# A change to a kernel

A Trainium2 kernel in raw Bass. Each change is traced through the code before it is run; then its result is given, and at the end why.

## The inputs

From the reference program:

~~~python
D_MODEL = 1024
BATCH = 1
SEQ = 256
DEPTH = 1
HEAD_DIM = 64
D_MIX = D_MODEL
MOBA_HEADS = (D_MIX // 2) // HEAD_DIM
NSA_HEADS = (D_MIX // 2) // HEAD_DIM
NSA_KV_GROUPS = 2
MOBA_BLOCK = 256
MOBA_TOPK = 3
MOBA_QCHUNK = 32
NSA_CMP_LEN = 32
NSA_CMP_STRIDE = 16
NSA_CMP_HIDDEN = 256
NSA_SLC_BLOCK = 64
NSA_SLC_TOPN = 16
NSA_WINDOW = 512
NSA_QCHUNK = 64
NSA_N_GATES = 3
REL_BUCKETS = 32
REL_MAX_EXACT = REL_BUCKETS // 2
REL_MAX_DIST = 128
N_BIAS_HEADS = MOBA_HEADS + NSA_HEADS
D_FF = 2816
RMS_EPS = 1e-6
PROJ_SIZES = (MOBA_HEADS * HEAD_DIM,) * 3 + (NSA_HEADS * HEAD_DIM,) + (NSA_KV_GROUPS * HEAD_DIM,) * 6 + (NSA_HEADS * NSA_N_GATES,)
D_IN_PROJ = sum(PROJ_SIZES)
PROJ_SPLITS = tuple(int(s) for s in np.cumsum(PROJ_SIZES)[:-1])
MIX_WIDTH = D_MODEL
PLE_DIM = 256
DA_WIDTH = MIX_WIDTH // 2
DA_HEADS = 4
DA_V_DIM = DA_WIDTH // DA_HEADS
DA_HEAD_DIM = DA_V_DIM // 2
ROT_DIM = DA_HEAD_DIM // 4
ROPE_THETA = 500000.0
Q_BLOCK = 128
HG_HEADS = 4
CHUNK = 64
def setup_inputs(seed=0):
    out = dict(first_inputs(seed))
    for name, value in second_inputs(seed + 1).items():
        if name != "x":
            out[name + "_2"] = value
    return out
def setup_inputs(seed=0):
    import zlib
    import numpy as np
    out = dict(_drawn_inputs(seed))
    spreads = {}
    factors = {'cmp_pos_k': 3.38,
     'lam_q1_2': 6.765,
     'lam_k1_2': 5.739,
     'lam_q2_2': 174.272,
     'hg_lb_gamma_2': 3.766,
     'hg_norm_g_2': 2.847,
     'ffn_conv_b_2': 6.377,
     'norm_ple_g_2': 21.254,
     'lam_k2_2': 64.0,
     'da_subln_g_2': 3.359,
     'norm_ffn_g_2': 2.862}
    for name, (base, spread) in spreads.items():
        noise = np.random.default_rng([zlib.crc32(name.encode()), seed]).standard_normal(out[name].shape)
        drawn = base * np.exp(spread * noise) if base else spread * noise
        out[name] = jnp.asarray(drawn.astype(out[name].dtype))
    for name, factor in factors.items():
        out[name] = (out[name] * factor).astype(out[name].dtype)
    return out
~~~

## The kernel

This version passes the check below. Parts that the changes do not touch are left out, as marked.

~~~python
import math
from contextlib import ExitStack
import numpy as np
import concourse.bass as bass
from concourse import mybir
F32 = mybir.dt.float32
F32R = mybir.dt.float32r
BF16 = mybir.dt.bfloat16
I32 = mybir.dt.int32
ALU = mybir.AluOpType
ACT = mybir.ActivationFunctionType
AX = mybir.AxisListType
P = 128
S = 256
M = S // P
D = 1024
KT = D // P
DFF = 2816
HID = 256
STEPS = DFF // HID
HD = 64
UNIT = 1024
RING = 6
# ... lines 24 to 50 left out
R_GAIN = 0
# ... lines 52 to 57 left out
C_ID = 0
C_LEVEL = C_ID + P
INNER = 5
NBLK = P // 4
C_OUTER = C_LEVEL + INNER * NBLK
C_BUCKET = C_OUTER + 2 * P
REV = 384
# ... lines 65 to 93 left out
def program(nc, t, out):
    ctx = ExitStack()
    with ctx:
        def sb(name, cols, dt=F32):
            return ctx.enter_context(nc.sbuf_tensor(name, [P, cols], dt))
        sems = {}
        def sem(name):
            if name not in sems:
                sems[name] = ctx.enter_context(nc.semaphore(name))
            return sems[name]
        raw = sb("w_raw", RING * UNIT)
        whi = sb("w_hi", RING * UNIT, F32R)
# ... lines 106 to 113 stand in the diff
        hb = sb("hb", M * 2 * HID)
        cv = sb("cv", 2 * S)
        junk = sb("junk", D, BF16)
        con = sb("con", C_ALL)
        cols_a = sb("cols_a", ROWS_A)
        cols_b = sb("cols_b", ROWS_B)
        gainb = sb("gainb", D)
        small = sb("small", 512)
        ARENA = 19800
        arena = sb("arena", ARENA)
        bank = [ctx.enter_context(nc.psum_tensor(f"bank{i}", [P, 512], F32)) for i in range(8)]
        def av(off, shape, p0=0, np_=P, tensor=arena, row=ARENA):
            n = 1
            for s_ in shape:
                n *= s_
            dims, step = [], n
            for s_ in shape:
                step //= s_
                dims.append([step, s_])
            return bass.AP(tensor=tensor[:].tensor, offset=p0 * row + off, ap=[[row, np_]] + dims)
        def raw_ap(tensor, row, off, dims, p0=0, np_=P):
            return bass.AP(tensor=tensor[:].tensor, offset=p0 * row + off, ap=[[row, np_]] + dims)
# ... lines 136 to 148 left out
        KC = a1.take(512)
        VC = a1.take(512)
# ... lines 151 to 177 left out
        QT0 = a2.take(1024)
        AT = a2.take(2048)
# ... lines 180 to 184 left out
        DE = a2.take(1024)
        DW = a2.take(512)
        ATN = a2.take(8 * NBLK)
# ... lines 188 to 194 stand in the diff
        lam_in = hb[:, 256:512]
        subln = hb[:, 768:896]
        posi = sb("posi", M, I32)
        SS, MS, RSTD = 0, 2, 4
        NM, DEN, RC, CF = 8, 160, 208, 256
        GATES = 32
# ... lines 201 to 209 left out
        ident = con[:, C_ID:C_ID + P]
        STG_AFTER = [2, 4, 4, 4, 6, 6, 8, 8, 10, 10]
        T_DEST = [KW, KC, VC, KS, QB, QB + 512, QA, QA + 512, KA, KA + 512]
        STG_FREE = {0: 0, 1: 1, 2: 4, 5: 6, 6: 8}
# ... lines 214 to 219 stand in the diff
            return bank[b][:, :].rearrange("p (k s) -> p k s", k=4)
        def dup(b, c0, n):
            return raw_ap(b, 512, c0, [[HD, n], [0, 2], [1, HD]])
        def head_of(a):
            if a >= 16:
                return a - 16, 0
            pair, r = divmod(a, 4)
            which, odd = divmod(r, 2)
            return 2 * pair + odd, which
# ... lines 229 to 302 left out
        X_ORDER = (0, 2, 1, 3)
        X_FIRST = ("x0_first", "x2_first")
        LANDED, TURNED, SCALED, ROUNDED, PARTED = 16, 17, 18, 19, 20
        W_LANDED, W_ROUNDED, W_PARTED = 32, 33, 34
        def x_half(c, h):
            m, n = divmod(X_ORDER[c], 2)
            return (x[:, m * D + n * 512 + h * S:m * D + n * 512 + (h + 1) * S],
                    t["x"][0, m * P:(m + 1) * P, n * 512 + h * S:n * 512 + (h + 1) * S])
# ... lines 311 to 317 stand in the diff
            def room(u):
                if u - RING in WHOLE:
                    sp.wait_ge(sem("w_used"), u - RING + 1)
                    return
                sp.wait_ge(*lo_ready(u - RING + 1))
            def dst(slot):
                return raw[:, slot * UNIT:(slot + 1) * UNIT]
            def load_cols(slot, w, k0, c0, width):
                for kk in range(2):
                    sp.dma_start(dst(slot)[:, kk * 512:kk * 512 + width],
                                 w[(k0 + kk) * P:(k0 + kk + 1) * P, c0:c0 + width]
                                 ).then_inc(sem(f"landed{slot}"), 16)
            def load_gu(slot, wg, wu, j, c0):
                for half, w in enumerate((wg, wu)):
                    sp.dma_start(dst(slot).rearrange("p (k n) -> p k n", k=2)[:, :, half * HID:(half + 1) * HID],
                                 w.rearrange("(k p) n -> p k n", p=P)[:, 2 * j:2 * j + 2, c0]
                                 ).then_inc(sem(f"landed{slot}"), 16)
# ... lines 335 to 338 left out
            def load_down(slot, w, r0):
                for n in range(2):
                    sp.dma_start(dst(slot)[:, n * 512:(n + 1) * 512], w[r0, n * 512:(n + 1) * 512]
                                 ).then_inc(sem(f"landed{slot}"), 16)
            def x_load(c):
                sp.dma_start(x_chunk(c), x_rows(c)).then_inc(sem(f"x_in{c}"), 16)
            def ffn(base, wg, wu, wd, first=False, ple=None):
                for j in range(4):
                    if base + j >= RING:
                        room(base + j)
                    if first and j == 0:
                        load_first(wg, wu, 0, "w_first")
                        to, of = x_half(0, 1)
                        sp.dma_start(to, of).then_inc(sem("x_in0"), 16)
# ... lines 353 to 358 left out
                if first:
                    for to, r0, nr, src in row_loads[:4]:
                        sp.dma_start(to[r0:r0 + nr, :], src).then_inc(sem("rows_act"), 16)
# ... lines 362 to 365 left out
                last = base + 6 * STEPS - 2
                if ple is not None:
                    room(U_PLES[0])
                    load_down(U_PLES[0] % RING, ple, slice(0, P))
                    last = U_LAST3
# ... lines 371 to 377 left out
            def step(base, wg, wu, wd, i, first=False):
                for j in range(6):
                    slot = (base + 4 + j) % RING
# ... lines 381 to 391 left out
            sp.dma_start(to, of).then_inc(sem("x0_first"), 16)
# ... lines 393 to 428 left out
        def _(pe):
# ... lines 430 to 435 left out
            def k_unit(slot, j, banks, w=512, at=None, tiles=range(M)):
                at = j if at is None else at
                wh = whi[:, slot * UNIT:(slot + 1) * UNIT].rearrange("p (k n) -> p k n", k=2)
                wl = wlo[:, slot * UNIT:(slot + 1) * UNIT].rearrange("p (k n) -> p k n", k=2)
                for m in tiles:
                    for kk in range(2):
                        k = 2 * at + kk
                        last = three(bank[banks[m]][:, 0:w], xT(xhi, k, m), xT(xlo, k, m),
                                     wh[:, kk, 0:w], wl[:, kk, 0:w], (j, kk) == (0, 0), (j, kk) == (3, 1))
                if M - 1 in tiles:
                    last.then_inc(sem("w_used"), 1)
            def turned_unit(slot, j, blocks=range(4)):
                wh = whi[:, slot * UNIT:(slot + 1) * UNIT].rearrange("p (k n) -> p k n", k=2)
                wl = wlo[:, slot * UNIT:(slot + 1) * UNIT].rearrange("p (k n) -> p k n", k=2)
                for kk in range(2):
                    k = 2 * j + kk
                    xh, xl = xhi[:, k * S:(k + 1) * S], xlo[:, k * S:(k + 1) * S]
                    for blk in blocks:
                        o = bank[blk // 2][:, (blk % 2) * S:(blk % 2 + 1) * S]
                        c = slice(blk * P, (blk + 1) * P)
                        pe.matmul(o, wh[:, kk, c], xh, start=(j, kk, blk % 2) == (0, 0, 0), stop=False)
                        pe.matmul(o, wh[:, kk, c], xl, start=False, stop=False)
# ... lines 458 to 463 stand in the diff
                for kk in range(2):
                    k = 2 * (at if x_at is None else x_at) + kk
                    mm = three(bank[bank_][:, :], xT(xh, k, m), xT(xl, k, m), wh[:, kk, :], wl[:, kk, :],
                               first and kk == 0, last_k and kk == 1)
                if m == M - 1:
                    mm.then_inc(sem("w_used"), 1)
            def tile_passes(u, banks, w=512, ready=None, nrm=None, between=None):
                for m in range(M):
                    for j in range(4):
# ... lines 473 to 476 left out
                        slot = (u + j) % RING
                        wh = whi[:, slot * UNIT:(slot + 1) * UNIT].rearrange("p (k n) -> p k n", k=2)
                        wl = wlo[:, slot * UNIT:(slot + 1) * UNIT].rearrange("p (k n) -> p k n", k=2)
                        for kk in range(2):
                            k = 2 * j + kk
                            last = three(bank[banks[m]][:, 0:w], xT(xhi, k, m), xT(xlo, k, m),
                                         wh[:, kk, 0:w], wl[:, kk, 0:w], (j, kk) == (0, 0), (j, kk) == (3, 1))
                        if m == M - 1:
                            last.then_inc(sem("w_used"), 1)
                        elif j == 3:
                            last.then_inc(sem("tile0_full"), 1)
# ... lines 488 to 491 left out
            def down_unit(slot, kt, first, stop=False):
                wh = whi[:, slot * UNIT:(slot + 1) * UNIT]
                wl = wlo[:, slot * UNIT:(slot + 1) * UNIT]
# ... lines 495 to 500 left out
                mm.then_inc(sem("w_used"), 1)
            def down_last(f, base, nxt):
# ... lines 503 to 505 left out
                for ch in range(4):
                    m, n = divmod(ch, 2)
                    for b in range(2):
                        if (ch, b) == (0, 1):
                            pe.wait_ge(sem("hlo_done"), STEPS * (f + 1))
                        o = ((u + b) % RING) * UNIT + n * 512
                        a = slice(b * S + m * P, b * S + (m + 1) * P)
                        mm = three(bank[2 + ch][:, :], hhi[:, a], hlo[:, a], whi[:, o:o + 512],
                                   wlo[:, o:o + 512], False, b == 1)
                    if ch < 3:
                        mm.then_inc(sem("acc_full"), 1)
                    else:
                        mm.then_inc(sem("w_used"), 2)
                    if ch >= 1:
                        norm_chunk(nxt, ch - 1)
            def turn(conv):
                for g in range(2 if conv else 1):
                    for kt in range(2):
                        for m in range(M):
                            src = hb[:, m * 512 + g * HID + kt * P:m * 512 + g * HID + (kt + 1) * P]
                            mm = pe.transpose(bank[6 + g][:, kt * S + m * P:kt * S + (m + 1) * P], src, ident)
                mm.then_inc(sem("t_full"), 1)
            def first_turn(c, h):
# ... lines 529 to 535 stand in the diff
                    for m in range(M):
                        if kk == 0:
                            pe.wait_ge(sem(X_FIRST[m]), PARTED)
                            pe.wait_ge(sem("w_first"), W_PARTED)
                        elif m == 0:
# ... lines 541 to 550 stand in the diff
                    if j != 3:
                        pe.wait_ge(sem("xlo_done"), 2 * (j // 2) + m + 1)
                    if m == 0:
                        pe.wait_ge(*lo_ready(j + 1))
                    wh = whi[:, j * UNIT:(j + 1) * UNIT].rearrange("p (k n) -> p k n", k=2)
                    wl = wlo[:, j * UNIT:(j + 1) * UNIT].rearrange("p (k n) -> p k n", k=2)
                    for kk in range(2):
                        k = 2 * j + kk
                        last = three(bank[m][:, :], xT(xhi, k, m), xT(xlo, k, m), wh[:, kk, :], wl[:, kk, :],
                                     k == 0, k == 7)
                    if m == 1:
                        last.then_inc(sem("w_used"), 1)
                    elif j == 3:
                        last.then_inc(sem("tile0_full"), 1)
                    if (m, j) == (0, 1):
                        norm_chunk(0, 3)
            def ffn(f, base):
                n0 = STEPS * f
                def gate_up_turn(i):
                    if not (isinstance(i, int) and i == 1 and f == 0):
                        pe.wait_ge(sem("hlo_done"), i + (n0 - 1))
                    turn(False)
                def gate_up_first(between):
                    for m in range(M):
                        pe.wait_ge(sem("h_done"), 2 * n0 + m + 1)
# ... lines 576 to 585 left out
                def gate_up(i):
                    for j in range(4):
                        pe.wait_ge(sem("lo_done"), i * 6 - lo_shift(base) + (base + 4 + j - 6 + 1))
                        if j == 0:
                            pe.wait_ge(sem("h_done"), i * 2 + 2 * n0)
# ... lines 591 to 593 left out
                def down(i, first=False, last=False):
                    for b in range(2):
                        if b == 0:
                            pe.wait_ge(sem("hlo_done"), i + n0)
                        if last and b == 1:
                            pe.wait_ge(sem("h_done"), 2 * n0 + 2 * STEPS)
# ... lines 600 to 602 left out
                if f > 0:
                    pe.wait_ge(sem("h_done"), 2 * n0)
# ... lines 605 to 630 left out
            def ple_unit(k):
# ... lines 632 to 634 left out
                for m in range(M):
                    for n in range(2):
                        c = slice(o + n * 512, o + (n + 1) * 512)
                        mm = three(bank[PLE_BANK[m, n]][:, :], xT(xhi, 4 + 2 * k + m, 1), xT(xlo, 4 + 2 * k + m, 1),
                                   whi[:, c], wlo[:, c], k == 0, k == 1)
                    if (k, m) == (1, 0):
                        norm_chunk(5, 3)
                mm.then_inc(sem("w_used"), 1)
            def ffn_conv(base):
                n0 = STEPS * 2
                def gate_up_first():
                    for half in range(2):
                        pe.wait_ge(sem("h_done"), 2 * n0 + half + 1)
                        for j in range(2):
                            if half == 0:
                                pe.wait_ge(*lo_ready(base + 4 + j + 1))
                            turned_unit((base + 4 + j) % RING, j, range(2 * half, 2 * half + 2))
                    pe.wait_ge(sem("hlo_done"), n0)
                    turn(True)
                    for j in range(2, 4):
                        pe.wait_ge(*lo_ready(base + 4 + j + 1))
                        turned_unit((base + 4 + j) % RING, j)
# ... lines 657 to 665 stand in the diff
                            pe.wait_ge(sem("hlo_done"), i + n0)
                        pe.wait_ge(sem("lo_done"), i * 6 - lo_shift(base) + (base + 4 + 4 + b - 6 + 1))
                        down_unit((base + 8 + b) % RING, b, first and b == 0)
                pe.wait_ge(sem("h_done"), 2 * n0)
                tile_passes(base, (0, 1), ready=16, nrm=4, between=lambda m, j: row_turn() if (m, j) == (1, 1) else None)
                pe.wait_ge(sem("row_done"), 1)
                gate_up_first()
                down(1, first=True)
# ... lines 674 to 679 stand in the diff
                pe.wait_ge(sem("h_done"), 2 * n0 + 2 * STEPS)
                pe.wait_ge(sem("p_turned"), 3)
                ple_unit(0)
                down_last(2, base, 5)
                ple_unit(1)
            def norm_chunk(n, c):
                m, h = divmod(X_ORDER[c] if n == 0 else c, 2)
                if n == 0:
                    pe.wait_ge(sem(f"x_in{X_ORDER[c]}"), 16)
# ... lines 689 to 692 left out
                for k in range(4):
                    mm = pe.transpose(bank[norm_bank(n, c)][:, k * P:(k + 1) * P],
                                      x[:, m * D + h * 512 + k * P:m * D + h * 512 + (k + 1) * P], ident)
                mm.then_inc(sem("nt_full"), 1)
# ... lines 697 to 701 left out
            def tgroup(g, src):
# ... lines 703 to 713 left out
                for q in range(2):
                    for m in range(M):
                        mm = pe.transpose(bank[2 + g % 2][:, q * S + m * P:q * S + (m + 1) * P], src(m, q), ident)
                mm.then_inc(sem("tg_full"), 1)
            def columns():
# ... lines 719 to 721 left out
                pe.transpose(bank[7][:, 0:ROWS_A], rows_a, ident[0:ROWS_A, 0:ROWS_A])
                pe.transpose(bank[7][:, P:P + ROWS_B], rows_b, ident[0:ROWS_B, 0:ROWS_B]).then_inc(sem("cols_full"), 1)
# ... lines 724 to 731 left out
            def warm(n):
                for _ in range(n):
                    pe.matmul(bank[0][:, :], zeros[:, 0:P], zeros[:, 0:512], start=True, stop=True)
            pe.wait_ge(sem("warm_in"), 1)
# ... lines 736 to 745 stand in the diff
                return av(STG + m * 768 + q * P, [P])
            def free01(n):
                pe.wait_ge(sem("pj_done"), 2 * n)
            def hid_unit(s_, j):
# ... lines 750 to 755 left out
                for kk in range(4):
                    c = (u % RING) * UNIT + kk * 256
# ... lines 758 to 760 left out
                mm.then_inc(sem("w_used"), 1)
# ... lines 762 to 902 left out
                        mm.then_inc(sem("w_used"), 2)
# ... lines 904 to 950 left out
            def tgroup2(g, p):
# ... lines 952 to 954 left out
                for q in range(2):
                    for m in range(M):
                        src = av(STG2 + STG2_AT[p] * 1024 + m * 512 + (2 * (g % 2) + q) * P, [P])
                        mm = pe.transpose(bank[2 + g % 2][:, q * S + m * P:q * S + (m + 1) * P], src, ident)
                mm.then_inc(sem("t2_full"), 1)
            def level(n):
# ... lines 961 to 980 left out
                for hh in range(2):
                    hd = 2 * pr + hh
                    for blk in range(2):
                        at = hd * S + blk * P
# ... lines 985 to 1103 left out
                            mm.then_inc(sem("w_used"), 1)
# ... lines 1105 to 1131 left out
        def _(act):
            def split(v):
                if v >= UNITS or v in WHOLE:
                    return
                slot = v % RING
                act.wait_ge(sem(f"landed{slot}"), 32 * (v // RING + 1))
                if v >= RING:
                    act.wait_ge(sem("w_used"), v - RING + 1)
                act.activation(whi[:, slot * UNIT:(slot + 1) * UNIT], raw[:, slot * UNIT:(slot + 1) * UNIT],
                               ACT.Copy).then_inc(sem("hi_done"), 1)
            def split_step(base, i, j):
                v0 = base + 4 + j
                slot = v0 % RING
                act.wait_ge(sem(f"landed{slot}"), i * 32 + 32 * (v0 // RING + 1))
                act.wait_ge(sem("w_used"), i * 6 + (v0 - RING + 1))
                act.activation(whi[:, slot * UNIT:(slot + 1) * UNIT], raw[:, slot * UNIT:(slot + 1) * UNIT],
                               ACT.Copy).then_inc(sem("hi_done"), 1)
            def norm_hi(n, chunks=range(4)):
                for c in chunks:
                    act.wait_ge(sem("xg_done"), 4 * n + c + 1)
                    at = X_ORDER[c] if n == 0 else c
                    act.activation(chunk_T(xhi, at), chunk_T(xg, at), ACT.Copy).then_inc(sem("xhi_done"), 1)
# ... lines 1154 to 1171 left out
            def ffn(f, base):
                n0 = STEPS * f
                def halves(i):
                    act.wait_ge(sem("w_used"), i * 6 + (base + 2))
# ... lines 1176 to 1178 left out
                def h_hi(i):
                    act.wait_ge(sem("t_full"), i + n0)
                    act.activation(hhi[:, :], bank[6][:, :], ACT.Copy).then_inc(sem("hhi_done"), 1)
# ... lines 1182 to 1194 left out
                act.wait_ge(sem("w_used"), base + 4)
# ... lines 1196 to 1203 left out
                with act.Fori(1, STEPS - 1) as i:
                    step(i)
                step(STEPS - 1)
                split_step(base, STEPS - 1, 4)
                act.wait_ge(sem("t_full"), n0 + STEPS)
                for kt in range(2):
                    if kt:
                        act.wait_ge(sem("w_used"), base + 6 * STEPS - 2)
                        act.wait_ge(sem("hlo_half"), f + 1)
                    act.activation(hhi[:, kt * S:(kt + 1) * S], bank[6][:, kt * S:(kt + 1) * S], ACT.Copy
                                   ).then_inc(sem("hhi_done" if kt else "hhi_half"), 1)
                split_step(base, STEPS - 1, 5)
            def ffn_conv(base):
                n0 = STEPS * 2
                def conv_mid(i):
# ... lines 1219 to 1226 stand in the diff
                        act.activation(cv[:, b * S:(b + 1) * S], src[:, b * S:(b + 1) * S], ACT.Identity,
                                       scale=sm(CW + 2 + b), bias=sm(CW + 6 + b)).then_inc(sem("mid_done"), 1)
# ... lines 1229 to 1234 stand in the diff
                    act.wait_ge(sem("hm_done"), i + 0)
                    act.activation(hhi[:, :], cv[:, :], ACT.Copy).then_inc(sem("hhi_done"), 1)
                def step(i):
                    split_step(base, i, 0)
                    conv_mid(i)
# ... lines 1240 to 1246 stand in the diff
                for j in range(4):
                    split(base + j + RING)
                step(1)
                with act.Fori(2, STEPS - 1) as i:
# ... lines 1251 to 1254 left out
                act.activation(chunk_T(xhi, 3), bank4(6), ACT.Copy).then_inc(sem("p_turned"), 1)
                conv_gelu(STEPS)
                for kt in range(2):
                    act.wait_ge(sem("w_used"), base + 6 * STEPS - 3 + kt)
                    act.wait_ge(sem("hm_done"), STEPS)
                    act.activation(hhi[:, kt * S:(kt + 1) * S], cv[:, kt * S:(kt + 1) * S], ACT.Copy
                                   ).then_inc(sem("hhi_done" if kt else "hhi_half"), 1)
                split_step(base, STEPS - 1, 4)
                split_step(base, STEPS - 1, 5)
# ... lines 1264 to 1269 left out
            def first_hi(c):
                act.wait_ge(sem(X_FIRST[c]), SCALED)
                act.activation(half_T(xhi, c, 0), half_T(xg, c, 0), ACT.Copy).then_inc(sem(X_FIRST[c]), 1)
            def second_hi(c):
                act.wait_ge(sem("xg_done"), c + 1)
                act.activation(half_T(xhi, c, 1), half_T(xg, c, 1), ACT.Copy).then_inc(sem("xhi_done"), 1)
            first_hi(0)
            act.wait_ge(sem("w_first"), W_LANDED)
            act.activation(whi[:, 0:512], raw[:, 0:512], ACT.Copy).then_inc(sem("w_first"), 1)
            first_hi(1)
            act.wait_ge(sem("landed0"), 32)
            act.activation(whi[:, 512:1024], raw[:, 512:1024], ACT.Copy).then_inc(sem("hi_done"), 1)
# ... lines 1282 to 1284 left out
            for m in range(M):
                for c in (2 * m, 2 * m + 1):
                    act.wait_ge(sem(f"x_in{c}"), 16)
# ... lines 1288 to 1304 left out
            def staged(p, u_end):
                if STG_FREE.get(p, 0):
                    act.wait_ge(sem("tg_full"), STG_FREE[p])
                act.wait_ge(sem("w_used"), u_end)
                r, b = sm(RSTD), bank[{1: 4, 2: 6}.get(p, 0)]
                if p == 0:
                    act.activation(av(VW, [P]), b[:, 128:256], ACT.Copy, scale=r)
                    act.activation(sm(GATES, 24), b[:, 256:280], ACT.Copy, scale=r).then_inc(sem("gates_raw"), 1)
                    act.activation(av(STG, [2, 2, HD]), dup(b, 0, 2), ACT.Copy, scale=r).then_inc(sem("pj_done"), 1)
                elif p == 1:
                    act.activation(av(VS, [P]), b[:, 384:512], ACT.Copy, scale=r)
                    act.activation(av(STG, [6, 2, HD]), dup(b, 0, 6), ACT.Copy, scale=r).then_inc(sem("pj_done"), 1)
                elif p == 7:
                    act.activation(av(VA, [512]), b[:, :], ACT.Copy, scale=r).then_inc(sem("pj_done"), 1)
# ... lines 1319 to 1340 left out
                act.wait_ge(sem("w_used"), (U_CK, U_CV)[s_][3] + 1)
# ... lines 1342 to 1374 left out
                act.wait_ge(sem("w_used"), U_VA + 4)
# ... lines 1376 to 1433 left out
                act.wait_ge(sem("w_used"), u_end)
# ... lines 1435 to 1498 left out
            def spread():
                act.wait_ge(sem("at_done"), 2 * INNER)
                for j in range(2):
                    last = act.activation(raw_ap(arena, ARENA, AT + j * NBLK, [[512, 4], [384, 2], [1, NBLK]],
# ... lines 1503 to 1582 left out
            act.wait_ge(sem("w_used"), U_GATE)
# ... lines 1584 to 1600 left out
            act.wait_ge(sem("w_used"), U_GATE + 4)
# ... lines 1602 to 1613 left out
            act.wait_ge(sem("w_used"), UNITS)
# ... lines 1615 to 1628 left out
        def _(dve):
# ... lines 1630 to 1636 left out
            def split_step(base, i, j):
                v0 = base + 4 + j
                s_ = slice((v0 % RING) * UNIT, (v0 % RING + 1) * UNIT)
                dve.wait_ge(sem("hi_done"), i * 6 + (v0 + 1 - whole(base)))
                dve.tensor_tensor(wlo[:, s_], raw[:, s_], whi[:, s_].bitcast(F32), ALU.subtract
                                  ).then_inc(sem("lo_done"), 1)
            def scaled(n, gain, c):
                dve.wait_ge(sem("nt_full"), 4 * n + c + 1)
                at = X_ORDER[c] if n == 0 else c
                g = cols_a[:, gain + 4 * (at % 2):gain + 4 * (at % 2) + 4].unsqueeze(2).to_broadcast([P, 4, P])
                dve.tensor_tensor(chunk_T(xg, at), bank4(norm_bank(n, c)), g, ALU.mult).then_inc(sem("xg_done"), 1)
# ... lines 1648 to 1653 left out
            def means(n):
                dve.wait_ge(sem("ss_done"), 2 * n + 2)
                dve.tensor_scalar(sm(MS, 2), sm(SS, 2), 1.0 / D, EPS, ALU.mult, ALU.add).then_inc(sem("ms_done"), 1)
# ... lines 1657 to 1661 left out
            def ffn(f, base):
                n0 = STEPS * f
                def halves(i, tiles=range(M)):
                    for m in tiles:
                        dve.wait_ge(sem("silu_done"), i * 2 + (2 * n0 + m + 1))
                        dve.scalar_tensor_tensor(hb[:, m * 512:m * 512 + HID], bank[m][:, HID:2 * HID],
                                                 sm(RSTD + m), sg[:, m * HID:(m + 1) * HID],
                                                 ALU.mult, ALU.mult).then_inc(sem("h_done"), 1)
                def h_lo(i):
                    dve.wait_ge(sem("hhi_done"), i + n0)
                    dve.tensor_tensor(hlo[:, :], bank[6][:, :], hhi[:, :].bitcast(F32), ALU.subtract
                                      ).then_inc(sem("hlo_done"), 1)
# ... lines 1674 to 1693 left out
                with dve.Fori(1, STEPS - 1) as i:
                    step(i)
                step(STEPS - 1)
                split_step(base, STEPS - 1, 4)
                for kt in range(2):
                    dve.wait_ge(sem("hhi_done" if kt else "hhi_half"), n0 + STEPS if kt else f + 1)
                    dve.tensor_tensor(hlo[:, kt * S:(kt + 1) * S], bank[6][:, kt * S:(kt + 1) * S],
                                      hhi[:, kt * S:(kt + 1) * S].bitcast(F32), ALU.subtract
                                      ).then_inc(sem("hlo_done" if kt else "hlo_half"), 1)
                split_step(base, STEPS - 1, 5)
            def ffn_conv(base):
                n0 = STEPS * 2
                def scaled_halves(i):
                    dve.wait_ge(sem("hlo_done"), i + n0)
                    dve.wait_ge(sem("w_used"), i * 6 + (base + 2))
                    for b in range(2):
# ... lines 1710 to 1715 stand in the diff
                    src = w[:, :, 2 * i - 2:2 * i] if isinstance(i, int) else w[:, :, bass.ds(i * 2 - 2, 2)]
                    dve.tensor_scalar(raw_ap(small, 512, CW, [[2, 4], [1, 2]]), src, 1.0, None, ALU.mult
                                      ).then_inc(sem("cw_done"), 1)
                def conv_taps(i):
                    gate = bank[6] if isinstance(i, int) and i == 1 else hb
                    dve.wait_ge(sem("mid_done"), i * 2)
                    for tap, dst, src in ((0, 1, 0), (2, 0, 1)):
                        for b in range(2):
                            if tap:
                                dve.wait_ge(sem("taps_done"), i * 4 - 3 + b)
                            o = cv[:, b * S + dst:b * S + dst + S - 1]
                            dve.scalar_tensor_tensor(o, gate[:, b * S + src:b * S + src + S - 1],
                                                     sm(CW + 2 * tap + b), o, ALU.mult, ALU.add
# ... lines 1729 to 1734 stand in the diff
                    dve.wait_ge(sem("hhi_done"), i + n0)
                    dve.tensor_tensor(hlo[:, :], cv[:, :], hhi[:, :].bitcast(F32), ALU.subtract
                                      ).then_inc(sem("hlo_done"), 1)
                def step(i):
                    conv_weights(i)
                    split_step(base, i, 0)
                    conv_taps(i)
                    conv_mul(i)
                    split_step(base, i, 1)
                    conv_lo(i)
                    split_step(base, i, 2)
                    if isinstance(i, int) and i > 1:
# ... lines 1747 to 1753 stand in the diff
                dve.wait_ge(sem("row_full"), 1)
                dve.tensor_copy(av(ROW, [S]), bank[7][:, 0:S]).then_inc(sem("row_done"), 1)
                dve.wait_ge(sem("w_used"), base + 4)
                dve.wait_ge(sem("h_done"), 2 * n0 + 1)
                dve.tensor_scalar(hb[:, 512:1024], bank[1][:, :], sm(RSTD + 1), None, ALU.mult).then_inc(sem("h_done"), 1)
# ... lines 1759 to 1761 left out
                with dve.Fori(2, STEPS - 1) as i:
# ... lines 1763 to 1766 left out
                dve.tensor_tensor(chunk_T(xlo, 3), bank4(6), chunk_T(xhi, 3).bitcast(F32), ALU.subtract
                                  ).then_inc(sem("p_turned"), 1)
                conv_mul(STEPS)
                split_step(base, STEPS - 1, 3)
                for kt in range(2):
                    c = slice(kt * S, (kt + 1) * S)
                    dve.wait_ge(sem("hhi_done" if kt else "hhi_half"), n0 + STEPS if kt else 3)
                    dve.tensor_tensor(hlo[:, c], cv[:, c], hhi[:, c].bitcast(F32), ALU.subtract
                                      ).then_inc(sem("hlo_done" if kt else "hlo_half"), 1)
                split_step(base, STEPS - 1, 4)
            def add_ffn(f, base, half=0.5):
                def update(c):
                    if c < 3:
                        dve.wait_ge(sem("acc_full"), 3 * f + c + 1)
                    else:
                        dve.wait_ge(sem("w_used"), U_LAST3 + 2 if f == 2 else base + 6 * STEPS)
# ... lines 1783 to 1785 left out
            def add_proj(base):
                def update(c):
                    if c == 1:
                        dve.wait_ge(sem("tile0_full"), TILE0_OUT[base])
                    else:
                        dve.wait_ge(sem("w_used"), base + 2 * (c % 2) + 6)
# ... lines 1792 to 1800 left out
            def first_scaled(c, h):
                if h:
                    dve.wait_ge(sem("nt_full"), c + 1)
                else:
                    dve.wait_ge(sem(X_FIRST[c]), TURNED)
                at = R_GAIN + 4 * (X_ORDER[c] % 2) + 2 * h
                dve.tensor_tensor(half_T(xg, c, h), half4(c, h), cols_a[:, at:at + 2].unsqueeze(2).to_broadcast([P, 2, P]),
                                  ALU.mult).then_inc(sem("xg_done" if h else X_FIRST[c]), 1)
            first_scaled(0, 0)
            first_scaled(1, 0)
            dve.wait_ge(sem("w_first"), W_ROUNDED)
# ... lines 1812 to 1821 stand in the diff
            split(2)
            scaled(0, R_GAIN, 3)
            split(3)
            split(4)
# ... lines 1826 to 1841 left out
            def small_values():
# ... lines 1843 to 1851 left out
                dve.tensor_reduce(sm(LAMT, 2), l4[:, :, 0, :], AX.X, ALU.add).then_inc(sem("lamt"), 1)
            def angles():
# ... lines 1854 to 1861 left out
                dve.tensor_scalar(kk, ang, 1.0 / (2 * math.pi), ROUND, ALU.mult, ALU.add).then_inc(sem("trig"), 1)
# ... lines 1863 to 1865 left out
                for n, part in enumerate(TWO_PI):
                    dve.scalar_tensor_tensor(ang, kk, -part, ang, ALU.mult, ALU.add).then_inc(sem("trig"), 1)
                    chain("trig", 5 + n)
                dve.tensor_scalar(rc, ang, math.pi / 2, None, ALU.add).then_inc(sem("trig"), 1)
# ... lines 1870 to 1872 left out
                dve.tensor_tensor(rc, rc, gt, ALU.add).then_inc(sem("trig"), 1)
                chain("trig", 10)
                dve.tensor_scalar(sm(TRIG, 32), sm(TRIG, 32), PI_LOW, -PI_LOW, ALU.min, ALU.max).then_inc(sem("trig"), 1)
            def small_values_end():
# ... lines 1877 to 1885 left out
                dve.tensor_scalar(sm(OML, 8), sm(LB, 8), -1.0, 1.0, ALU.mult, ALU.add).then_inc(sem("lb_done"), 1)
# ... lines 1887 to 1898 left out
                dve.wait_ge(sem("w_used"), u_end)
# ... lines 1900 to 1915 left out
            def z(s_):
                dve.wait_ge(sem("tg_done"), 2 + s_)
                src = (KC, VC)[s_]
# ... lines 1919 to 2018 left out
            def scale(a):
# ... lines 2020 to 2025 left out
                for m, (lo_, n) in enumerate(((0, P), (P, S))):
                    o = av(EX + (a % 2) * REV + lo_, [n])
                    if a < 16:
                        last = dve.tensor_scalar(o, o, sm(RC + 2 * a + m), sm(GATES + 24 * m + 3 * h + 1 + which),
                                                 ALU.mult, ALU.mult)
                    else:
                        last = dve.tensor_scalar(o, o, sm(RC + 2 * a + m), None, ALU.mult)
                last.then_inc(sem("scaled"), 1)
            def o_out(i):
# ... lines 2035 to 2040 left out
                for m in range(M):
                    o, b = xg[:, (4 + p) * S + m * P:(4 + p) * S + (m + 1) * P], bank[6 + m][:, REV:512]
                    if which or p == 3:
                        last = dve.tensor_tensor(o, b, o, ALU.add)
                    else:
                        last = dve.tensor_copy(o, b)
# ... lines 2047 to 2056 left out
            def pair_lo(k):
                for m in range(M):
                    dve.wait_ge(sem("pair_hi"), 2 * k + m + 1)
                    c = slice(k * S + m * P, k * S + (m + 1) * P)
                    last = dve.tensor_tensor(xlo[:, c], bank[6 + m][:, REV:512], xhi[:, c].bitcast(F32), ALU.subtract)
# ... lines 2062 to 2115 left out
                    dve.wait_ge(sem("w_used"), U_OUT1 + 8)
# ... lines 2117 to 2145 left out
                dve.wait_ge(sem("w_used"), U_IN2 + 4 * p + 4)
# ... lines 2147 to 2179 left out
            def level(n):
# ... lines 2181 to 2204 left out
                for hh in range(2):
                    last = dve.copy_predicated(
# ... lines 2207 to 2431 left out
        def _(pool):
            def lo(n, chunks=range(4)):
                for c in chunks:
                    pool.wait_ge(sem("xhi_done"), 4 * n + c + 1)
                    at = X_ORDER[c] if n == 0 else c
# ... lines 2437 to 2459 left out
            for i, name in enumerate(("da_subln_g_2", "hg_norm_g_2")):
                pool.dma_start(hb[:, 768 + i * P:896 + i * P], t[name][0].partition_broadcast(P)).then_inc(sem("vec_in"), 16)
# ... lines 2462 to 2492 left out
            def rotate(n, p):
# ... lines 2494 to 2505 left out
                pool.tensor_tensor(x2, r[2], r[3], ALU.add).then_inc(sem("rot_done"), 1)
# ... lines 2507 to 2525 left out
            for m in range(M):
                pool.wait_ge(sem("pk_done"), 11 + m)
                o = av(HGS + 512 * m, [4, P])
                pool.tensor_tensor(o, o, raw_ap(hb, 1024, 896, [[0, 4], [1, P]]), ALU.mult).then_inc(sem("hgs_done"), 1)
            lo(4)
            for m in range(M):
# ... lines 2532 to 2537 stand in the diff
    "cmp_w2_k", "cmp_pos_v", "cmp_w1_v", "cmp_w2_v", "w_out", "norm_ffn2", "w_ffn2_gate", "w_ffn2_up",
    "w_ffn2_down", "rel_bias", "norm_final", "p_2", "positions_2", "norm_mix_g_2", "w_in_2", "lam_q1_2",
    "lam_k1_2", "lam_q2_2", "lam_k2_2", "da_subln_g_2", "hg_lb_gamma_2", "hg_norm_g_2", "w_out_2",
# ... lines 2541 to 2543 left out
def kernel(**inputs):
# ... lines 2545 to 2553 left out
    t["con"] = nc.dram_tensor("in_constants", (P, C_ALL), F32, kind="ExternalInput").ap()
# ... lines 2555 to 2558 left out
~~~

## The check

Each version is built for the chip and then run in the instruction-level simulator with its race detector on. The run must end, and the outputs must be finite and agree with the reference within bounds. A version can fail by a data race, a semaphore race, a deadlock, NaN or inf, wrong values, a read of memory that it has not written, or a refusal by the build. The simulator fills memory that was never written with NaN and refuses most reads of bytes that still belong to an earlier tile.

## Change 1, to the kernel above

~~~diff
--- before.py
+++ after.py
@@ -106,8 +106,8 @@
         wlo = sb("w_lo", RING * UNIT, F32R)
         x = sb("x", M * D)
         xg = sb("xg", KT * S)
-        xhi = sb("x_hi", KT * S, F32R)
-        xlo = sb("x_lo", KT * S, F32R)
+        xhl = sb("x_hi_lo", 2 * KT * S, F32R)
+        xhi, xlo = xhl[:, 0:KT * S], xhl[:, KT * S:2 * KT * S]
         hhi = sb("h_hi", 2 * S, F32R)
         hlo = sb("h_lo", 2 * S, F32R)
         sg = sb("sg", 2 * HID)
@@ -188,7 +188,7 @@
         DWT = TA
         KMIX = (DV, DV + 512)
         ROT, PIN = DW, STG2
-        ROW = QT0
+        ROW, SMALL_PART = QT0, QT0 + S
         PLE_BANK = {(0, 0): 0, (1, 0): 1, (0, 1): 6, (1, 1): 7}
         T_AT = {1: (arena, ARENA, TA), 2: (arena, ARENA, TB), 4: (cv, 2 * S, 0), 8: (sg, 2 * HID, 0),
                 16: (sg, 2 * HID, 256), 32: (sg, 2 * HID, 384), 64: (sg, 2 * HID, 448)}
@@ -214,6 +214,7 @@
         def chunk_T(tensor, c):
             m, n = divmod(c, 2)
             return tensor[:, n * 4 * S:(n + 1) * 4 * S].rearrange("p (k s) -> p k s", k=4)[:, :, m * P:(m + 1) * P]
+        WIDE = (0, 1, 6, 7)
         def norm_bank(n, c):
             return 2 + c if n == 5 else 6 + c % 2
         def bank4(b):
@@ -311,7 +312,7 @@
         def half_T(tensor, c, h):
             return chunk_T(tensor, X_ORDER[c])[:, 2 * h:2 * h + 2, :]
         def half4(c, h):
-            return bank4(norm_bank(0, c))[:, 2 * h:2 * h + 2, :]
+            return bank4(2 + c if h else norm_bank(0, c))[:, 2 * h:2 * h + 2, :]
         block = ctx.enter_context(nc.Block())
         @block.sync
         def _(sp):
@@ -458,6 +459,22 @@
                         mm = pe.matmul(o, wl[:, kk, c], xh, start=False, stop=(j, kk, blk % 2) == (3, 1, 1))
                 if 3 in blocks:
                     mm.then_inc(sem("w_used"), 1)
+            def wide_unit(slot, j):
+                wh = whi[:, slot * UNIT:(slot + 1) * UNIT].rearrange("p (k n) -> p k n", k=2)
+                wl = wlo[:, slot * UNIT:(slot + 1) * UNIT].rearrange("p (k n) -> p k n", k=2)
+                for kk in range(2):
+                    k = 2 * j + kk
+                    xh = xhi[:, k * S:(k + 1) * S]
+                    xhl_k = raw_ap(xhl, 2 * KT * S, k * S, [[KT * S, 2], [1, S]])
+                    for blk in range(4):
+                        o, c = bank[WIDE[blk]], slice(blk * P, (blk + 1) * P)
+                        if (j, kk) == (0, 0):
+                            pe.matmul(o[:, :], wh[:, kk, c], xhl_k, start=True, stop=False)
+                            pe.matmul(o[:, 0:S], wl[:, kk, c], xh, start=False, stop=False)
+                        else:
+                            pe.matmul(o[:, 0:S], wl[:, kk, c], xh, start=False, stop=False)
+                            mm = pe.matmul(o[:, :], wh[:, kk, c], xhl_k, start=False, stop=(j, kk) == (3, 1))
+                mm.then_inc(sem("w_used"), 1)
             def half_unit(slot, bank_, m, first, last_k, at, xh=xhi, xl=xlo, x_at=None):
                 wh = whi[:, slot * UNIT:(slot + 1) * UNIT].rearrange("p (k n) -> p k n", k=2)
                 wl = wlo[:, slot * UNIT:(slot + 1) * UNIT].rearrange("p (k n) -> p k n", k=2)
@@ -529,7 +546,7 @@
                 for k in range(2 * h, 2 * h + 2):
                     m, n = divmod(X_ORDER[c], 2)
                     at = m * D + n * 512 + k * P
-                    mm = pe.transpose(bank[norm_bank(0, c)][:, k * P:(k + 1) * P], x[:, at:at + P], ident)
+                    mm = pe.transpose(bank[2 + c if h else norm_bank(0, c)][:, k * P:(k + 1) * P], x[:, at:at + P], ident)
                 return mm
             def opening():
                 for kk in range(2):
@@ -541,10 +558,6 @@
                             pe.wait_ge(*lo_ready(1))
                         c = slice(kk * 512, (kk + 1) * 512)
                         last = three(bank[m][:, :], xT(xhi, kk, m), xT(xlo, kk, m), whi[:, c], wlo[:, c], kk == 0, False)
-                    if kk == 0:
-                        for c in range(2):
-                            pe.wait_ge(sem(f"x_in{X_ORDER[c]}"), 16)
-                            first_turn(c, 1).then_inc(sem("nt_full"), 1)
                 last.then_inc(sem("w_used"), 1)
                 norm_chunk(0, 2)
                 for m, j in ((0, 1), (1, 1), (0, 2), (0, 3), (1, 2), (1, 3)):
@@ -657,9 +670,12 @@
                 def gate_up(i):
                     for j in range(4):
                         pe.wait_ge(sem("lo_done"), i * 6 - lo_shift(base) + (base + 4 + j - 6 + 1))
+                        if isinstance(i, int):
+                            turned_unit((base + 4 + j) % RING, j)
+                            continue
                         if j == 0:
                             pe.wait_ge(sem("h_done"), i * 2 + 2 * n0)
-                        turned_unit((base + 4 + j) % RING, j)
+                        wide_unit((base + 4 + j) % RING, j)
                 def down(i, first=False):
                     for b in range(2):
                         if b == 0:
@@ -674,6 +690,7 @@
                 with pe.Fori(2, STEPS - 1) as i:
                     gate_up(i)
                     down(i)
+                pe.wait_ge(sem("h_done"), 2 * n0 + 2 * (STEPS - 1))
                 ple_turn()
                 gate_up(STEPS - 1)
                 down(STEPS - 1)
@@ -736,10 +753,16 @@
             warm(6)
             pe.wait_ge(sem("con_in"), 32)
             pe.transpose(bank[4][:, 0:8], rows_a[0:8, :], ident[0:8, 0:8]).then_inc(sem("gain0_full"), 1)
-            for c in range(2):
-                pe.wait_ge(sem(X_FIRST[c]), LANDED)
-                first_turn(c, 0).then_inc(sem(X_FIRST[c]), 1)
-            warm(7)
+            pe.wait_ge(sem("x0_first"), LANDED)
+            first_turn(0, 0).then_inc(sem("x0_first"), 1)
+            warm(2)
+            pe.wait_ge(sem("x2_first"), LANDED)
+            first_turn(1, 0).then_inc(sem("x2_first"), 1)
+            pe.wait_ge(sem("x_in0"), 16)
+            first_turn(0, 1).then_inc(sem("nt_full"), 1)
+            pe.wait_ge(sem("x_in2"), 16)
+            first_turn(1, 1).then_inc(sem("nt_full"), 1)
+            warm(2)
             ffn(0, U_FFN1)
             tile_passes(U_KW, (0, 1), 280, ready=4, nrm=1)
             def stg_tile(m, q):
@@ -1219,8 +1242,11 @@
                     if isinstance(i, int) and i == 1:
                         act.wait_ge(sem("t_full"), n0 + 1)
                         src = bank[6]
+                    elif isinstance(i, int) and i == STEPS:
+                        act.wait_ge(sem("h_done"), i * 2 + 2 * n0)
+                        src = hb
                     else:
-                        act.wait_ge(sem("h_done"), i * 2 + 2 * n0)
+                        act.wait_ge(sem("by_row"), i * 2 - 3)
                         src = hb
                     act.wait_ge(sem("cw_done"), i + 0)
                     for b in range(2):
@@ -1229,6 +1255,13 @@
                 def conv_gelu(i):
                     act.wait_ge(sem("taps_done"), i * 4)
                     act.activation(sg[:, :], cv[:, :], ACT.Gelu).then_inc(sem("gelu_done"), 1)
+                def small_part(i):
+                    act.wait_ge(sem("w_used"), i * 6 + (base + 2))
+                    for q in range(2):
+                        if q == 0:
+                            act.wait_ge(sem("h_done"), i * 2 + 2 * n0)
+                        act.activation(av(SMALL_PART + q * S, [S]), bank[WIDE[2 + q]][:, S:2 * S], ACT.Copy
+                                       ).then_inc(sem("small_out"), 1)
                 def conv_hi(i):
                     if not (isinstance(i, int) and i == 1):
                         act.wait_ge(sem("w_used"), i * 6 + (base - 2))
@@ -1240,7 +1273,10 @@
                     conv_gelu(i)
                     split_step(base, i, 1)
                     conv_hi(i)
-                    for j in range(2, 4 if isinstance(i, int) and i > 1 else 6):
+                    split_step(base, i, 2)
+                    if not isinstance(i, int):
+                        small_part(i)
+                    for j in range(3, 4 if isinstance(i, int) and i > 1 else 6):
                         split_step(base, i, j)
                 act.wait_ge(sem("tile0_full"), TILE0_FFN[2])
                 act.activation(hb[:, 0:512], bank[0][:, :], ACT.Copy, scale=sm(RSTD)).then_inc(sem("h_done"), 1)
@@ -1710,6 +1746,21 @@
                         dve.tensor_tensor(hb[:, b * 512:(b + 1) * 512].rearrange("p (k n) -> p k n", k=2),
                                           bank[b][:, :].rearrange("p (k n) -> p k n", k=2),
                                           raw_ap(arena, ARENA, ROW, [[0, 2], [1, S]]), ALU.mult).then_inc(sem("h_done"), 1)
+                def raw_halves(i):
+                    dve.wait_ge(sem("hlo_done"), i + n0)
+                    dve.wait_ge(sem("w_used"), i * 6 + (base + 2))
+                    for b in range(2):
+                        if isinstance(i, int):
+                            dve.tensor_copy(hb[:, b * 512:(b + 1) * 512], bank[b][:, :]).then_inc(sem("h_done"), 1)
+                            continue
+                        for q in range(2):
+                            o, pair = hb[:, b * 512 + q * S:b * 512 + (q + 1) * S], bank[WIDE[2 * b + q]]
+                            if b == 0:
+                                last = dve.tensor_reduce(o, raw_ap(pair, 512, 0, [[1, S], [S, 2]]), AX.X, ALU.add)
+                            else:
+                                dve.wait_ge(sem("small_out"), i * 2 + (q - 3))
+                                last = dve.tensor_tensor(o, pair[:, 0:S], av(SMALL_PART + q * S, [S]), ALU.add)
+                        last.then_inc(sem("h_done"), 1)
                 def conv_weights(i):
                     dve.wait_ge(sem("hlo_done"), i + (n0 - 1))
                     w = cols_b[:, :].rearrange("p (j k) -> p j k", j=4)
@@ -1729,6 +1780,8 @@
                                                      ).then_inc(sem("taps_done"), 1)
                 def conv_mul(i):
                     up = bank[7][:, :] if isinstance(i, int) and i == 1 else hb[:, 512:1024]
+                    if not isinstance(i, int) or 1 < i < STEPS:
+                        dve.wait_ge(sem("by_row"), i * 2 - 2)
                     dve.wait_ge(sem("gelu_done"), i + 0)
                     dve.tensor_tensor(cv[:, :], sg[:, :], up, ALU.mult).then_inc(sem("hm_done"), 1)
                 def conv_lo(i):
@@ -1747,7 +1800,7 @@
                         conv_weights(STEPS)
                         scaled_halves(i)
                         return
-                    scaled_halves(i)
+                    raw_halves(i)
                     for j in range(3, 6):
                         split_step(base, i, j)
                 split(base + RING)
@@ -1812,10 +1865,10 @@
             dve.tensor_tensor(wlo[:, 0:512], raw[:, 0:512], whi[:, 0:512].bitcast(F32), ALU.subtract
                               ).then_inc(sem("w_first"), 1)
             first_scaled(0, 1)
-            first_scaled(1, 1)
             dve.wait_ge(sem("hi_done"), 1)
             dve.tensor_tensor(wlo[:, 512:1024], raw[:, 512:1024], whi[:, 512:1024].bitcast(F32), ALU.subtract
                               ).then_inc(sem("lo_done"), 1)
+            first_scaled(1, 1)
             split(1)
             scaled(0, R_GAIN, 2)
             means(0)
@@ -2532,6 +2585,13 @@
                 pool.dma_start(av(PIN + m * 256, [256]), t["p_2"][0, 0, m * P:(m + 1) * P, :]).then_inc(sem("p_in"), 16)
             pool.wait_ge(sem("nx_ready"), 16)
             pool.dma_start(gainb[:, :], t["final_norm_g_2"].partition_broadcast(P)).then_inc(sem("gain_in"), 16)
+            pool.wait_ge(sem("row_done"), 1)
+            with pool.Fori(1, STEPS - 1) as i:
+                for b in range(2):
+                    pool.wait_ge(sem("h_done"), i * 2 + (4 * STEPS + 1 + b))
+                    o = hb[:, b * 512:(b + 1) * 512].rearrange("p (k n) -> p k n", k=2)
+                    pool.tensor_tensor(o, o, raw_ap(arena, ARENA, ROW, [[0, 2], [1, S]]), ALU.mult
+                                       ).then_inc(sem("by_row"), 1)
             lo(5)
 _NAMES = [
     "x", "norm_ffn1", "w_ffn1_gate", "w_ffn1_up", "w_ffn1_down", "norm_mix", "w_in", "cmp_pos_k", "cmp_w1_k",
~~~

### Trace

1. Hunks in order.
- `x_hi`, `x_lo` become halves of one tensor `xhl` [P, 4096] F32R; `xhi`, `xlo` are now slices.
- `SMALL_PART = QT0 + S` names arena columns behind `ROW`.
- `WIDE = (0, 1, 6, 7)` names banks.
- `half4` and `first_turn` use bank 2+c for half 1.
- `wide_unit` is new on the tensor queue.
- `opening()` loses the half-1 turns, which move ahead of `ffn(0, …)`; the warm counts change.
- `gate_up` uses `turned_unit` for Python ints and `wide_unit` inside the loop; an `h_done` wait precedes `ple_turn`.
- Scalar: `conv_mid` waits `by_row`; `small_part` is added, with `small_out`.
- Vector: `raw_halves` replaces `scaled_halves` except at the last step; `conv_mul` waits `by_row`; `first_scaled(1, 1)` moves.
- Pool: a loop multiplies `hb` by `ROW` in place and raises `by_row`.

2. `xhl`. KT*S = 2048, so each half is 2048 columns, with the same total bytes as before. `chunk_T` slices `tensor[:, …]` and rearranges, which works on a slice. The printed `raw_ap` uses name `arena`, `small`, `hb`, a bank or `xhl`, never `xhi` with a row of KT*S. Left-out lines may use it otherwise; nothing printed does.

3. Does `wide_unit` compute the same sum? `raw_ap(xhl, 2 * KT * S, k * S, [[KT * S, 2], [1, S]])` reads xhi block k, then xlo block k: 512 columns, one bank. At (0,0) the first matmul has `start=True` over all 512 columns, then wl·xh adds into 0:256. Later trips add wl·xh to 0:256 and wh·[xh|xl] to 0:512. At the end columns 0:256 hold wh·xh + wl·xh and 256:512 hold wh·xl. Only one start occurs per bank, so the skill's PSUM warning about a second `first_mm` clearing an open group is not met. `mm` is bound by kk = 1 even for j = 0.

4. Recombination. `raw_halves` for b=0 reduces `[[1, S], [S, 2]]` on banks 0 and 1, giving left plus right. For b=1 it adds `pair[:, 0:S]` of bank 6 or 7 to the SBUF copy from `small_part`, so there is one PSUM tensor input, as the PSUM page of the Trainium skill requires. Block 2b+q goes to `hb` column b*512+q*256, the same place `turned_unit` gives it through bank blk//2, half blk%2. Everything is fp32.

5. Counts of `h_done`. STEPS = 11 and n0 = 22, so 2·n0 = 44. The two opening copies make 45 and 46. `raw_halves(1)` makes 47 and 48; `raw_halves(9)` makes 63 and 64; `scaled_halves(10)` makes 65 and 66. The pool loop runs i = 1..9 (the end is exclusive, since `step(STEPS - 1)` follows the other loops) and waits 2i + 45 + b: i=1 gives 47, 48; i=5 gives 55, 56; i=9 gives 63, 64. These agree.

6. Counts of `by_row`. Trip i leaves 2i. `conv_mid(2)` waits 1, `conv_mul(2)` waits 2; `conv_mid(6)` waits 9 and `conv_mul(6)` 10; `conv_mid(10)` waits 17 and `conv_mul(10)` 18, the final value. `conv_mid(11)` takes the `STEPS` branch, waiting 66, because `scaled_halves(10)` has already applied ROW. `conv_mul(11)` skips the wait by `1 < i < STEPS`. No chunk is scaled twice or left unscaled.

7. Can vector overwrite `hb` while pool is still in it? `raw_halves(i+1)` follows `conv_mul(i+1)`, which waited `by_row` 2i, covering both halves. Scalar's gate read is closed by `mid_done` in `conv_taps`. While pool scales half 0, vector writes half 1: disjoint columns. Vector's own gate read in `conv_taps` comes after `mid_done`, which scalar raised after seeing `by_row`.

8. Counts of `small_out`. Scalar runs i = 2..9, two each: 16. Vector waits 2i + q − 3: 1 and 2 at i=2, 9 and 10 at i=6, 15 and 16 at i=9. Overwriting `SMALL_PART` at trip i needs `h_done` 2i+44, which is the completion of `raw_halves(i-1)`, its reader.

9. Bank use inside the loop. `small_part(i)` and `raw_halves(i)` both wait `w_used` 6i+base+2. Gate units for i are base+4+j+6(i−1), so the last completes at that count. Scalar reads bank 6 while vector is in 0 or 1; vector enters bank 6 after `small_out` 2i−3, when scalar is in 7; it enters 7 after 2i−2. Could tensor write under them? `wide_unit` of trip i+1 follows the `h_done` wait of 2i+46 at j = 0, which is the second half of `raw_halves(i)`. Down products use banks 2 to 5, as `down_last` shows.

10. First trip: banks 6 and 7 earlier held the turned gate and up of chunk 1. `gate_up(2)` waits 48, raised by `raw_halves(1)` after `hlo_done` for chunk 1, hence after `conv_taps(1)` and `conv_mul(1)`; scalar's read of bank 6 came before through `mid_done`. This closes.

11. Last trip: `gate_up(10)` is an int and has lost its own `h_done` wait. The new wait before `ple_turn` is 44 + 20 = 64, the same value the old line gave at i=10, and it also covers bank 6 for `ple_turn`.

12. Deadlock. `small_part(i)` precedes scalar `split_step(i, 3)`. That split waits `w_used` 6i + base+4+3−5 = 6i+base+2, identical to `small_part`'s wait, so nothing is newly held behind it. Its other wait needs `raw_halves(i-1)`, which needs `small_part(i-1)`, `hlo_done` of trip i-1 and earlier products. Pool reaches its loop after `row_done`; every wait there is fed by vector or scalar, and `lo(5)` belongs to the norm after this block. No cycle appears.

13. Arena. `SMALL_PART` spans QT0+256 to QT0+768, inside `QT0 = a2.take(1024)`. Scalar writes it before vector reads. The offsets behind `STG2` (hence `PIN`) are left out; the printed lines show no alias of QT0 other than `ROW`.

14. Opening. `first_turn(0,1)` fills columns 256:512 of bank 2 and `first_turn(1,1)` those of bank 3; `half4(c, 1)` reads the same places. Each turn waits the right load: `x_in0` for X_ORDER[0]=0, `x_in2` for X_ORDER[1]=2. `nt_full` rises 1, 2 in order, matching `nt_full` c+1. Vector now does the weight remainder between the two, waiting `hi_done` 1; scalar's printed route there needs `w_first`, `X_FIRST` and `landed0`, none dependent on `xg_done`.

15. Do moved turns collide? Vector reads bank 6 or 7 for half 0 while tensor writes 2 or 3. `norm_chunk(0, 2)` reuses bank 6 after `opening()` waited `PARTED`, which follows `first_scaled(0,0)`; bank 7 likewise. Banks 2 and 3 are reused by the first down product, long after the `xlo_done` waits in the j=1 units, which imply `xg_done`. Warm-ups touch only bank 0.

16. Weighing: no count, bank or operand fails. The riskiest new access is vector's read of banks 6 and 7 beside scalar's copy of the same banks, closed by `dve.wait_ge(sem("small_out"), i * 2 + (q - 3))`, with tensor held off by `h_done`. Residual doubt is left-out uses of `xhi` as a whole tensor and the unseen arena layout. The forecast is a pass.

Verdict before the run: it passes the check (chance of passing: 83 in 100).

### Result

The version passed the check. It also gave the right result on a Trainium2 chip.

## Why change 1 passed

A near version failed with a data race:

~~~text
PsumBankConflict: PSUM bank conflict (core 0): PE WRITE(bank6) and the earlier DVE READ(bank6) both use PSUM bank 6, partitions 0-31, and nothing orders them: the earlier instruction is DVE instruction #5 and engine PE is only synchronized with DVE instructions through #1.
Prior Instruction I-5178 : DVE TensorTensor wait:S[x0_first]>=17 out=[dt.float32@xg_set:[[2048, 128], [256, 2], [1, 128]]] in=[dt.float32@bank6_set:[[512, 128], [1, 256]], dt.float32@cols_a_set:[[104, 128], [1, 2], [0, 128]]] op=AluOpType.mult  update:S[x0_first]++1
[cut]
~~~

From that version to this one:

~~~diff
--- before.py
+++ after.py
@@ -313,5 +313,5 @@
             return chunk_T(tensor, X_ORDER[c])[:, 2 * h:2 * h + 2, :]
         def half4(c, h):
-            return bank4(norm_bank(0, c))[:, 2 * h:2 * h + 2, :]
+            return bank4(2 + c if h else norm_bank(0, c))[:, 2 * h:2 * h + 2, :]
         block = ctx.enter_context(nc.Block())
         @block.sync
@@ -547,5 +547,5 @@
                     m, n = divmod(X_ORDER[c], 2)
                     at = m * D + n * 512 + k * P
-                    mm = pe.transpose(bank[norm_bank(0, c)][:, k * P:(k + 1) * P], x[:, at:at + P], ident)
+                    mm = pe.transpose(bank[2 + c if h else norm_bank(0, c)][:, k * P:(k + 1) * P], x[:, at:at + P], ident)
                 return mm
             def opening():
~~~

The weakest place is the moved half-1 transposes. They now stand before `ffn(0, U_FFN1)` and wait only for data, for example `pe.wait_ge(sem("x_in0"), 16)`. The vector engine may then still be in `first_scaled(0, 0)`, reading bank 6.

`bank[2 + c if h else norm_bank(0, c)]` in `first_turn`, and the same choice in `half4`, send half 1 to banks 2 and 3.

The near version wrote `norm_bank(0, c)`, which is bank 6 for c = 0. The message names the reader: I-5178 waits `x0_first` >= 17 (`TURNED`) and reads 256 columns of bank 6, so it is `first_scaled(0, 0)`. The part of the message shown does not name the writing instruction. The only tensor-engine line that differs moves the half-1 turns, and the one on bank 6 is `first_turn(0, 1)`.

The two halves occupy different columns, which does not help: the skill's PSUM page says two engines in one bank and quadrant collide even at disjoint columns. The message applies that rule.

Before the change, the half-1 turns stood in `opening()` after `pe.wait_ge(sem(X_FIRST[m]), PARTED)`. That value (20) comes after the vector read has raised the semaphore to 18. The wait still guards `norm_chunk(0, 2)`, the next writer of bank 6.

The trace in hindsight. Step 15 decided it: "Vector reads bank 6 or 7 for half 0 while tensor writes 2 or 3" is the separation the near version lacked, and the same step supplies the `PARTED` wait for the next use of bank 6. Step 16 ranked the `small_out` pair as riskiest, whereas the near failure lay in the opening. Recounted, `h_done` 47 to 66, `by_row` up to 18 and `small_out` up to 16 agree. Step 2 (unseen uses of `xhi`), step 13 (arena offsets) and part of step 12 (earlier Pool waits) rested on left-out lines. The simulator pass shows no fault from them there, and the chip run gave the right result.

To carry over. When a TensorE transpose is moved ahead of a semaphore wait, check whether that wait also kept it off a PSUM bank that VectorE still reads. Different columns of one bank and quadrant are not separate; another bank is.
